# A change to a kernel

A Trainium2 kernel in raw Bass. Each change is traced through the code before it is run; then its result is given, and at the end why.

## The inputs

From the reference program:

~~~python
D_MODEL = 1024
BATCH = 1
SEQ = 1024
DEPTH = 1
GRID_W = 64
CTX_LEN = 256
D_MIX = D_MODEL
HG_WIDTH = D_MIX // 2
HG_HEAD_DIM = 128
HG_HEADS = HG_WIDTH // HG_HEAD_DIM
HG_EXPAND = 128
HG_KDIM = HG_HEADS * HG_EXPAND
POOL_WIDTH = D_MIX - HG_WIDTH
POOL_WINDOWS = (2, 4, 8, 16)
POOL_GROUP = POOL_WIDTH // len(POOL_WINDOWS)
IN_COLS = 2 * HG_KDIM + HG_KDIM + 2 * HG_WIDTH + POOL_WIDTH
CHUNK = 64
N_EXPERTS = 32
TOP_K = 4
D_FF = D_MODEL
SWIGLU_LIMIT = 7.0
SWIGLU_ALPHA = 1.702
MOE_BLOCK = 128
EPS = 1e-6
kernel_name = "hybrid_hgrn2_pool_moe_dit_block"
_drawn_inputs = setup_inputs
def setup_inputs(seed: int = 0) -> dict:
    key = jax.random.key(seed)
    ks = jax.random.split(key, 26)
    L, D, E, F = DEPTH, D_MODEL, N_EXPERTS, D_FF
    nrm = lambda k, s, sc: jax.random.normal(k, s, jnp.float32) * sc
    return {
        "x": nrm(ks[0], (BATCH, SEQ, D), 1.0),
        "c": nrm(ks[1], (BATCH, D), 1.0),
        "ctx": nrm(ks[2], (BATCH, CTX_LEN, D), 1.0),
        "c_ctx": nrm(ks[3], (D,), 1.0),
        "w_ada": nrm(ks[4], (L, D, 6 * D), 0.5 / math.sqrt(D)),
        "b_ada": nrm(ks[5], (L, 6 * D), 0.02),
        "g_pre_mix": 1.0 + nrm(ks[6], (L, D), 0.02),
        "g_post_mix": 1.0 + nrm(ks[7], (L, D), 0.02),
        "g_pre_ffn": 1.0 + nrm(ks[8], (L, D), 0.02),
        "g_post_ffn": 1.0 + nrm(ks[9], (L, D), 0.02),
        "w_in": nrm(ks[10], (L, D, IN_COLS), 1.0 / math.sqrt(D)),
        "w_out": nrm(ks[11], (L, D_MIX, D), 1.0 / math.sqrt(D_MIX)),
        "hgrn_lb_logits": nrm(ks[12], (L + 1, 2, HG_KDIM), 0.1),
        "hgrn_norm": 1.0 + nrm(ks[13], (L, HG_WIDTH), 0.02),
        "pool_w": nrm(ks[14], (L, len(POOL_WINDOWS), POOL_GROUP, POOL_GROUP), 1.0 / math.sqrt(POOL_GROUP)),
        "pool_scale": 1.0 + nrm(ks[15], (L, POOL_WIDTH), 0.1),
        "w_router": nrm(ks[16], (L, D, E), 1.0 / math.sqrt(D)),
        "b_router": nrm(ks[17], (L, E), 0.01),
        "w_gate": nrm(ks[18], (L, E, D, F), 1.0 / math.sqrt(D)),
        "b_gate": nrm(ks[19], (L, E, F), 0.01),
        "w_up": nrm(ks[20], (L, E, D, F), 1.0 / math.sqrt(D)),
        "b_up": nrm(ks[21], (L, E, F), 0.01),
        "w_down": nrm(ks[22], (L, E, F, D), 1.0 / math.sqrt(F)),
        "b_down": nrm(ks[23], (L, E, D), 0.01),
    }
def setup_inputs(seed=0):
    import zlib
    import numpy as np
    out = dict(_drawn_inputs(seed))
    spreads = {}
    factors = {'ctx': 6.955,
     'c_ctx': 8.0,
     'g_pre_mix': 3.838,
     'g_post_mix': 3.349,
     'g_post_ffn': 8.0,
     'hgrn_lb_logits': 8.0,
     'hgrn_norm': 5.713,
     'b_router': 3.001,
     'b_gate': 8.0,
     'b_up': 8.0,
     'b_down': 8.0}
    for name, (base, spread) in spreads.items():
        noise = np.random.default_rng([zlib.crc32(name.encode()), seed]).standard_normal(out[name].shape)
        drawn = base * np.exp(spread * noise) if base else spread * noise
        out[name] = __import__('jax').numpy.asarray(drawn.astype(out[name].dtype))
    for name, factor in factors.items():
        out[name] = (out[name] * factor).astype(out[name].dtype)
    return out
~~~

## The kernel

This version passes the check below. Parts that the changes do not touch are left out, as marked.

~~~python
from contextlib import ExitStack
import concourse.bass as bass
from concourse import mybir
ALU = mybir.AluOpType
ACT = mybir.ActivationFunctionType
AX_X = mybir.AxisListType.X
F32 = mybir.dt.float32
BF16 = mybir.dt.bfloat16
U32 = mybir.dt.uint32
I32 = mybir.dt.int32
P = 128
KIB = 1024
# ... lines 13 to 15 left out
TOP_K = 4
# ... lines 17 to 20 left out
BLOCK = 128
HALF_BLOCK = 64
FAR = 8192.0
def hybrid_block_kernel(nc, x, c, ctx_tok, c_ctx, w_ada, b_ada, g_pre_mix, g_post_mix, g_pre_ffn,
                        g_post_ffn, w_in, w_out, lb_logits, hgrn_norm, pool_w, pool_scale, w_router,
                        b_router, w_gate, b_gate, w_up, b_up, w_down, b_down, out):
    SEQ, D = x.shape[1], x.shape[2]
    CTX = ctx_tok.shape[1]
    KT = D // P
    TL, TC = SEQ // P, CTX // P
# ... lines 31 to 33 left out
    NE = w_router.shape[2]
# ... lines 35 to 37 left out
    ITEMS = NE + TOP_K * SEQ // BLOCK - 1
    NTAB = ITEMS + 5
# ... lines 40 to 42 left out
    with ExitStack() as st:
        def sem(name):
            return st.enter_context(nc.semaphore(name))
        def region(lo, hi):
            at = [16512 + int(lo * KIB)]
            def take(name, *shape, dt=F32, parts=P):
                n = 2 if dt == BF16 else 4
                for s in shape:
                    n *= s
                t = nc.alloc_sbuf_tensor_at(name, [parts, *shape], dt, offset=at[0])
                at[0] += (n + 31) // 32 * 32
                assert at[0] <= 16512 + hi * KIB, name
                return t
            return take
        ps = st.enter_context(nc.psum_tensor("ps", [P, 8, 512], F32))
        xn_dram = nc.dram_tensor("xn_rows", [SEQ, D], F32).ap()
        y_dram = nc.dram_tensor("y_rows", [SEQ + 2 * P, D], F32).ap()
        y_halves = y_dram.rearrange("r (h c) -> (r h) c", h=2)
        hxT = region(0, 40)("hxT", KT, TOK)
        vec_rows = region(0, 1)("vec_rows", P, parts=120)
        mixT = region(40, 72)("mixT", 2 * HEADS, SEQ)
        box = [region(48, 56)("box0", 2048), region(132, 140)("box1", 2048)]
        r = region(141, 165)
        ring = [r(f"w_ring{s}", KT, QW) for s in range(3)]
        r = region(108, 140)
        ring += [r(f"w_first{s}", KT, QW) for s in range(4)]
        r = region(165, 189)
        ring += [r(f"w_first{s}", KT, QW) for s in range(4, 7)]
        diag_t = region(141, 149)("diag_t", 2 * KT, P)
        r = region(64, 108)
        x_all, junk = r("x_all", NT, D), r("junk", D)
        r = region(72, 108)
        Qd = [r("q_fwd", SEQ)[:], r("q_bwd", SEQ)[:]]
        Kd = [r("k_fwd", TOK)[:], r("k_bwd", TOK)[:]]
        Fd = [r("f_fwd", TOK)[:], r("f_bwd", TOK)[:]]
        q_s, o_tok = r("q_sig", SEQ), r("o_tok", TL, P)
        r = region(108, 132)
# ... lines 80 to 82 left out
        q_raw = r("q_raw", SEQ)
        r = region(165, 191)
# ... lines 85 to 87 left out
        pw_sb = region(191, 193)("pw_sb", NG, P)
        wo_sb = region(0, 32)("w_out", KT, D)
        x1 = region(108, 140)("x1", TL, D)
        r = region(141, 165)
        hx2T = [r("hx2T0", KT, P), r("hx2T1", KT, P)]
        xn_t = [r("xn0", D), r("xn1", D)]
# ... lines 94 to 118 stand in the diff
        sel, oh_gu, oh_d = r("sel", TL, BLOCK, dt=BF16), r("oh_gu", P, dt=BF16), r("oh_d", P, dt=BF16)
        w_tab, sidx_tab = r("w_tab", NTAB), r("sidx_tab", NTAB, 2, dt=U32)
        r = region(141, 157)
        xg, xT, h_sb, hT = r("xg", D), r("xT", KT, BLOCK), r("h_sb", D), r("hT", KT, BLOCK)
        r = region(161, 181)
        gate_sb, up_sb, sig_sb, _, yrow = (r(n, D) for n in ("gate_sb", "up_sb", "sig_sb", "gap", "yrow"))
        r = region(189, 193)
        pos, rtab = r("pos", TL, NE), r("rtab", TL, NE)
        iota_b, cnt_t = r("iota_b", BLOCK), r("cnt_t", GRID_W)
        r = region(193, 206.84375)
        ident, ones, vecT = r("ident", P), r("ones", P), r("vecT", 120)
# ... lines 130 to 133 left out
        ssq, rs_v, rs_s, rs_t, rstd = (r(n, 40) for n in ("ssq", "rs_v", "rs_s", "rs_t", "rstd"))
        wr_sb, br_sb = r("wr_sb", KT, NE), r("br_sb", NE, parts=1)
        masks = r("masks", 2, LEVELS, P // 2)
        cnt_c, cnt_r = r("cnt_c", NG, GRID_W), r("cnt_r", NG, GRID_H)
        iota_e, upper_bf, ones_bf = r("iota_e", NE), r("upper_bf", P, dt=BF16), r("ones_bf", P, dt=BF16)
        upper_f = r("upper_f", P)
        iota_i = r("iota_i", NTAB)
        posb, tok_f, sidx_f, row_f = r("posb", TL), r("tok_f", 1), r("sidx_f", 1), r("row_f", 1)
        gidx, sidx_cur = r("gidx", 1, dt=U32), r("sidx_cur", 2, dt=U32)
        row_mul, row_add = r("row_mul", 2, 2), r("row_add", 2, 2)
        slot_const, part_e, part_t = r("slot_const", TL, 3), r("part_e", 1), r("part_t", 1)
        spare = r("spare", 1)
        r = region(206.84375, 207.875)
        o_junk = r("o_junk", P)
        slot_ids = region(206.84375, 207.875)("slot_ids", 2, BLOCK)
# ... lines 149 to 248 left out
        vec_in, x_in, misc_in = sem("vec_in"), [sem(f"x_in{k}") for k in range(3)], sem("misc_in")
        ring_in = [sem(f"ring_in{s}") for s in range(len(ring))]
        consts, passed = sem("consts"), sem("passed")
        pool_chain, dve_chain, act_chain = sem("pool_chain"), sem("dve_chain"), sem("act_chain")
        vec_psum, vec_sb, cond_sig, cond_ready, lb_ready = (
            sem(n) for n in ("vec_psum", "vec_sb", "cond_sig", "cond_ready", "lb_ready"))
        lb_diff = sem("lb_diff")
        ada_psum, mod_ready = sem("ada_psum"), sem("mod_ready")
        sq_done, var_ready, root_ready = sem("sq_done"), sem("var_ready"), sem("root_ready")
        xn_ready = sem("xn_ready")
        xt0_psum, xt0_act, xt0_dve = sem("xt0_psum"), sem("xt0_act"), sem("xt0_dve")
        proj_psum, proj_evac = sem("proj_psum"), sem("proj_evac")
        qk_ready, lev_psum, lev_put = sem("qk_ready"), sem("lev_psum"), sem("lev_put")
        diag_psum, diag_put = sem("diag_psum"), sem("diag_put")
        kT_psum, kT_ready, u_psum, state_ready = sem("kT_psum"), sem("kT_ready"), sem("u_psum"), sem("state_ready")
        o_psum, o_ready = sem("o_psum"), sem("o_ready")
        box_used = sem("box_used")
        gated = sem("gated")
        wo_in, x1_in, brow_in = sem("wo_in"), sem("x1_in"), sem("brow_in")
        diag_ready, zeros_set = sem("diag_ready"), sem("zeros_set")
        yx_psum, yx_used, xn2_ready, xt2_psum, xt2_ready = (
# ... lines 270 to 277 stand in the diff
        xg_in, xT_psum, xT_ready = sem("xg_in"), sem("xT_psum"), sem("xT_ready")
        oh_ready, gu_used, gate_ready, gu_evac, sig_ready, h_ready = (
            sem(n) for n in ("oh_ready", "gu_used", "gate_ready", "gu_evac", "sig_ready", "h_ready"))
        hT_psum, hT_ready, d_used, yr_ready = sem("hT_psum"), sem("hT_ready"), sem("d_used"), sem("yr_ready")
        sidx_copied, y_added = sem("sidx_copied"), sem("y_added")
        fin_sq, fin_ready, out_done = (sem(n) for n in ("fin_sq", "fin_ready", "out_done"))
        Y_ZERO = SEQ // P + 2
        W_GATE, W_UP, W_DOWN = (w[0].rearrange("e (k p) n -> e p k n", p=P) for w in (w_gate, w_up, w_down))
        def last_item(eng):
            return eng.value_load(int_n[0:1, 0:1], min_val=NE - 1, max_val=ITEMS - 1)
        def item_expert(eng, m):
            return eng.value_load(int_e[0:1, bass.ds(m, 1)], min_val=0, max_val=NE - 1)
        def item_variant(eng, m):
            return eng.value_load(int_v[0:1, bass.ds(m, 1)], min_val=0, max_val=1)
        def last_item_of(eng, e):
            return eng.value_load(int_last[0:1, bass.ds(e, 1)], min_val=0, max_val=ITEMS - 1)
# ... lines 294 to 303 left out
        def _(sp):
# ... lines 305 to 341 left out
            for part in range(3):
                for m, b in enumerate((b_gate, b_up, b_down)):
                    sp.dma_start(bias_rows[part * NE:(part + 1) * NE, m, :], b[0]).then_inc(brow_in, 16)
# ... lines 345 to 354 left out
            sp.wait_ge(tables, 1)
# ... lines 356 to 371 left out
            sp.dma_start(out[0, (TL - 1) * P:SEQ, :], x1[:, TL - 1, :]).then_inc(out_done, 16)
            sp.wait_ge(out_done, 16 * TL)
        @block.gpsimd
        def _(pool):
            count = [0]
            def link(ins):
                count[0] += 1
                ins.then_inc(pool_chain, 1)
                pool.wait_ge(pool_chain, count[0])
# ... lines 381 to 443 left out
            for g, w in enumerate(WINDOWS):
# ... lines 445 to 482 left out
                G.tensor_tensor(ug, m, ug, ALU.subtract).then_inc(box_used, 1)
# ... lines 484 to 498 left out
            G.tensor_copy(bias_pc[2 * NE:3 * NE], bias_rows[2 * NE:3 * NE]).then_inc(pieces, 1)
            for k in range(2):
                pool.wait_ge(xn2_out[k], 16 * TL // 2)
            pool.wait_ge(tables, 1)
            n_last = last_item(pool)
            def gather(m):
# ... lines 505 to 508 left out
                G.indirect_dma_start(xg[:], None, xn_dram,
                                     bass.IndirectOffsetOnAxis(ap=gidx[:, 0:1], axis=0)).then_inc(xg_in, 16)
# ... lines 511 to 530 left out
        def _(act):
            A = nc.scalar
            count = [0]
            def link(ins):
                count[0] += 1
                ins.then_inc(act_chain, 1)
                act.wait_ge(act_chain, count[0])
            def root(n, lo, hi):
                act.wait_ge(var_ready, n + 1)
                A.activation(rs_s[:, lo:hi], rs_v[:, lo:hi], ACT.Sqrt).then_inc(root_ready, 1)
            act.wait_ge(vec_sb, 1)
            A.activation(sigc[:], vecT[:, V_C:V_C + 2 * KT], ACT.Sigmoid).then_inc(cond_sig, 1)
            act.wait_ge(lb_diff, 1)
            A.activation(lbT[:, 0, :], lbd[:], ACT.Sigmoid)
            A.activation(lbT[:, 1, :], lbd[:], ACT.Sigmoid, scale=-1.0).then_inc(lb_ready, 1)
            def evacuate(us):
                for ui in us:
# ... lines 548 to 550 left out
                    if kind == "a":
# ... lines 552 to 554 left out
                        A.copy(ada_rows[:, ai % 2, :], b[:, 0:QW]).then_inc(proj_evac, 1)
                    elif kind == "v":
# ... lines 557 to 559 left out
                        if t < TL:
                            A.copy(v_tok[:, t, :], b[:, 0:P])
                            A.activation(sig_g[:, t, :], b[:, P:2 * P], ACT.Sigmoid).then_inc(proj_evac, 1)
                        else:
                            A.copy(v_tok[:, t, :], b[:, 0:P]).then_inc(proj_evac, 1)
                    elif kind == "f":
                        h, d, part = a[:3]
# ... lines 567 to 572 left out
                    elif kind == "q":
                        h, _, part = a[:3]
# ... lines 575 to 577 left out
                        A.copy(q_raw[:, part * 512:part * 512 + 512], b).then_inc(proj_evac, 1)
                    elif kind == "u":
                        g, part = a[:2]
                        A.copy(mixT[:, HEADS + g, part * 512:part * 512 + 512], b).then_inc(proj_evac, 1)
# ... lines 582 to 591 left out
                    elif kind == "gain":
                        k, half = a[:2]
                        A.copy(gain[k][:, half * HALF:(half + 1) * HALF], b).then_inc(proj_evac, 1)
            evacuate(range(n_ada_first))
            def squares(k):
                t0, nt, _ = XPARTS[k]
                act.wait_ge(x_in[k], 16)
                for t in range(t0, t0 + nt):
                    ins = A.activation(junk[:], x_all[:, t, :], ACT.Square, accum_out=ssq[:, t:t + 1])
# ... lines 601 to 607 left out
            for g, (k, t0, nt, s) in enumerate(XGROUPS):
                if g == KT:
                    squares(2)
                if g % 2 == 0:
                    act.wait_ge(xt0_psum, g + 1)
                    A.activation(hxT[:, k, t0 * P:(t0 + nt) * P], ps[:, 3 + g % 4, 0:nt * P], ACT.Identity,
# ... lines 614 to 616 left out
            for h in range(HEADS):
# ... lines 618 to 622 left out
                for j, (d, lo, hi) in enumerate(BATCHES):
# ... lines 624 to 626 left out
                    A.copy(kT_sb[j % 2][:, 0:(hi - lo) * P], ps[:, 5, 0:(hi - lo) * P]).then_inc(kT_ready, 1)
                    evacuate(head_units[h][LEVELS + j])
                for half in range(2):
                    act.wait_ge(o_psum, 2 * h + half + 1)
                    for k in range(4):
                        ch = 4 * half + k
                        link(A.activation(o_junk[:], ps[:, 5 + half, k * P:(k + 1) * P], ACT.Square,
                                          accum_out=ssq[:, h * TL + ch:h * TL + ch + 1]))
                    A.copy(o_tok[:, 4 * half:4 * half + 4, :],
# ... lines 636 to 638 left out
            def transposed_tile(t):
                act.wait_ge(xt2_psum, t + 1)
                if t >= 2:
                    act.wait_ge(logit_psum, t - 1)
                for k in range(KT):
# ... lines 644 to 649 stand in the diff
                A.activation(wide_t[:], ps[:, b:b + 2, :].rearrange("p a n -> p (a n)"), ACT.Square,
                             accum_out=ssq[:, 0:1]).then_inc(sq_done, 1)
                root(ROOT_YX + 2 * t, 0, 1)
                act.wait_ge(yx_used, t + 1)
                if t >= 2:
                    act.wait_ge(xn2_out[t % 2], 16 * (t // 2))
                    act.wait_ge(xt2_psum, t - 1)
                A.activation(xn_t[t % 2][:], x1[:, t, :], ACT.Square, accum_out=ssq[:, 0:1]).then_inc(sq_done, 1)
# ... lines 658 to 666 stand in the diff
                    for k in range(4 * half, 4 * half + 4):
                        last = A.activation(xT[:, k, :], ps[:, 6 + half, (k % 4) * P:(k % 4 + 1) * P], ACT.Identity,
                                            bias=mod[:, 3 * KT + k, 0:1], scale=A2[:, k:k + 1])
                last.then_inc(xT_ready, 1)
            def sigmoid(m):
                act.wait_ge(gate_ready, m + 1)
                A.activation(sig_sb[:], gate_sb[:], ACT.Sigmoid, scale=SWIGLU_ALPHA).then_inc(sig_ready, 1)
            def weighted_rows(m):
# ... lines 675 to 678 left out
                A.activation(yrow[:], ps[:, 4:6, :].rearrange("p a n -> p (a n)"), ACT.Copy,
                             scale=w_tab[:, bass.ds(m, 1)]).then_inc(yr_ready, 1)
            act.wait_ge(tables, 1)
# ... lines 682 to 694 left out
            for t in range(TL):
                act.wait_ge(y_in[t % 2], 16 * (t // 2 + 1))
                A.activation(wide_t[:], xn_t[t % 2][:], ACT.Square, accum_out=ssq[:, 0:1]).then_inc(fin_sq, 1)
                root(ROOT_YX + 2 * TL + t, 0, 1)
        @block.vector
        def _(dve):
            V = nc.vector
            count = [0]
            def link(ins):
                count[0] += 1
                ins.then_inc(dve_chain, 1)
                dve.wait_ge(dve_chain, count[0])
            n_root = [0]
            def rsqrt(n, lo, hi, width):
# ... lines 709 to 713 left out
                link(V.reciprocal(rs_s[:, c_], rs_s[:, c_]))
                link(V.tensor_tensor(rs_t[:, c_], rs_s[:, c_], rs_s[:, c_], ALU.mult))
                link(V.tensor_tensor(rs_t[:, c_], rs_t[:, c_], rs_v[:, c_], ALU.mult))
                link(V.tensor_scalar(rs_t[:, c_], rs_t[:, c_], -0.5, 1.5, ALU.mult, ALU.add))
                link(V.tensor_tensor(rstd[:, c_], rs_s[:, c_], rs_t[:, c_], ALU.mult))
# ... lines 719 to 721 left out
            V.tensor_tensor(lbd[:], vecT[:, V_LB:V_LB + 2 * HEADS], vecT[:, V_LB + 2 * HEADS:V_LB + 4 * HEADS],
                            ALU.subtract).then_inc(lb_diff, 1)
# ... lines 724 to 773 left out
            for h in range(HEADS):
# ... lines 775 to 784 left out
                for d in range(2):
                    V.tensor_tensor(Qd[d], q_s[:], Fd[d][:, 0:SEQ], ALU.mult).then_inc(qk_ready, 1)
                if h:
                    gate_head(h - 1)
                for half in range(2):
                    dve.wait_ge(diag_psum, 2 * h + half + 1)
                    V.copy_predicated(att[:, 4 * half:4 * half + 4, :],
                                      ident[:].bitcast(U32).unsqueeze(1).to_broadcast([P, 4, P]),
                                      ps[:, 5 + half, :].rearrange("p (c t) -> p c t", t=P)).then_inc(diag_put, 1)
                dve.wait_ge(diag_put, 2 * h + 2)
                for lv in range(LEVELS):
                    w = 1 << lv
                    nb = P // (2 * w)
                    for d in range(2):
                        dve.wait_ge(lev_psum, 2 * (h * LEVELS + lv) + d + 1)
                        for part in range(2):
                            mk = masks[:, d, lv, :]
                            last = V.copy_predicated(
                                att[:, 4 * part:4 * part + 4, :].rearrange("p c (b two j) -> p c b two j", two=2, j=w
                                                                           )[:, :, :, 1 - d, :],
                                mk.bitcast(U32).rearrange("p (b j) -> p b j", j=w).unsqueeze(1).to_broadcast(
                                    [P, 4, nb, w]),
                                ps[:, 3 + d, part * 256:part * 256 + 256].rearrange("p (c b j) -> p c b j", c=4, j=w))
                        last.then_inc(lev_put, 1)
                        q_half, k_half = (1, 0) if d == 0 else (0, 1)
                        V.tensor_tensor(blocks(Qd[d], w, q_half), blocks(Qd[d], w, q_half),
                                        firsts(Fd[d], w, 1 - q_half, SEQ), ALU.mult)
# ... lines 812 to 838 left out
            link(V.scalar_tensor_tensor(out=A2[:], in0=mod[:, 4 * KT:5 * KT, 0], scalar=1.0,
                                        in1=vecT[:, V_GPF:V_GPF + KT], op0=ALU.add, op1=ALU.mult))
            V.tensor_tensor(diag_t[:], ident[:].unsqueeze(1).to_broadcast([P, 2 * KT, P]),
                            gpost[:].rearrange("p a k -> p (a k)").unsqueeze(2).to_broadcast([P, 2 * KT, P]),
                            ALU.mult).then_inc(diag_ready, 1)
# ... lines 844 to 849 stand in the diff
                rsqrt(ROOT_YX + 2 * t, 0, 1, D)
                yx = ps[:, b:b + 2, :].rearrange("p a n -> p (a n)")
                link(V.scalar_tensor_tensor(out=wide_t[:], in0=yx, scalar=rstd[:, 0:1], in1=gain[0][:],
                                            op0=ALU.mult, op1=ALU.mult))
                V.tensor_tensor(x1[:, t, :], x1[:, t, :], wide_t[:], ALU.add).then_inc(yx_used, 1)
                dve.wait_ge(sq_done, len(XPARTS) + 2 + 2 * t)
                rsqrt(ROOT_YX + 1 + 2 * t, 0, 1, D)
                if t >= 2:
# ... lines 858 to 934 stand in the diff
                e = item_expert(dve, m)
                v = item_variant(dve, m)
                lk(V.tensor_scalar(posb[:], pos[:, :, bass.ds(e, 1)].rearrange("p t o -> p (t o)"),
                                   tab_b[:, bass.ds(m, 1)], None, ALU.subtract))
                V.tensor_tensor(sel[:], slot_ids[:, bass.ds(v, 1), :].to_broadcast([P, TL, BLOCK]),
                                posb[:].unsqueeze(2).to_broadcast([P, TL, BLOCK]), ALU.is_equal
                                ).then_inc(sel_ready, 1)
            def slots(m, lk, first=False):
# ... lines 943 to 948 left out
                lk(V.tensor_reduce(out=tok_f[:], in_=t3[:, 0:2], axis=AX_X, op=ALU.add))
                V.tensor_copy(gidx[:], tok_f[:])
                lk(V.scalar_tensor_tensor(out=sidx_f[:], in0=t3[:, 2:3], scalar=spare[:, 0:1], in1=tok_f[:],
                                          op0=ALU.mult, op1=ALU.subtract))
# ... lines 953 to 958 left out
                V.tensor_reduce(out=w_tab[:, bass.ds(m, 1)],
                                in_=t3[:, 3:RW].rearrange("p (a e) -> p e a", a=3)[:, bass.ds(e, 1), :].rearrange(
                                    "p o a -> p (o a)"), axis=AX_X, op=ALU.add).then_inc(idx_ready, 1)
            def one_hot(out, m):
                return V.tensor_scalar(out[:], part_e[:].to_broadcast([P, P]), tab_e[:, bass.ds(m, 1)], None,
                                       ALU.is_equal)
# ... lines 965 to 1027 left out
        def _(pe):
            T = nc.tensor
            pe.wait_ge(consts, 1)
            pe.wait_ge(vec_in, 160)
            T.transpose(ps[:, 7, 0:120], vec_rows[:], ident[0:120, 0:120]).then_inc(vec_psum, 1)
# ... lines 1033 to 1044 left out
            def run(us):
                for ui in us:
# ... lines 1047 to 1080 left out
                    else:
                        for k in range(KT):
# ... lines 1083 to 1087 left out
                            elif kind == "f":
                                h, d, part = a[:3]
                                lo, hi = ((0, 512), (512, SEQ), (SEQ, TOK))[part]
                                last = T.matmul(b[:, 0:hi - lo], w[:, k, d * P:(d + 1) * P], hxT[:, k, lo:hi], **go)
                            elif kind == "q":
                                part = a[2]
                                last = T.matmul(b, w[:, k, 0:P], hxT[:, k, part * 512:part * 512 + 512], **go)
                            else:
                                g, part = a[:2]
# ... lines 1097 to 1114 left out
            for h in range(HEADS):
# ... lines 1116 to 1125 left out
                for lv in range(LEVELS):
                    w = 1 << lv
                    for d in range(2):
# ... lines 1129 to 1131 left out
                        for ch in range(TL):
                            cs = slice(ch * P, (ch + 1) * P)
                            q = Qd[d][:, cs].rearrange("p (b two j) -> p b two j", two=2, j=w)[:, :, 1 - d, :]
                            last = T.matmul(ps[:, 3 + d, ch * 64:(ch + 1) * 64], Kd[d][:, cs], q,
# ... lines 1136 to 1138 left out
                for j, (d, lo, hi) in enumerate(BATCHES):
# ... lines 1140 to 1143 left out
                    for n in range(lo, hi):
                        ch = SCAN[d][n]
                        last = T.transpose(ps[:, 5, (n - lo) * P:(n - lo + 1) * P], Kd[d][:, ch * P:(ch + 1) * P],
                                           ident[:])
# ... lines 1148 to 1154 left out
                    for n in range(lo, hi):
                        ch = SCAN[d][n]
                        last = T.matmul(ps[:, 6, (n - lo) * P:(n - lo + 1) * P],
# ... lines 1158 to 1162 left out
                for half in range(2):
                    for k in range(4):
                        ch = 4 * half + k
                        o = ps[:, 5 + half, k * P:(k + 1) * P]
                        T.matmul(o, att[:, ch, :], v_tok[:, ch, :], start=True, stop=False)
                        T.matmul(o, Qd[0][:, ch * P:(ch + 1) * P], states[0][:, ch, :], start=False, stop=False)
                        last = T.matmul(o, Qd[1][:, ch * P:(ch + 1) * P], states[1][:, TL - 1 - ch, :],
# ... lines 1170 to 1173 left out
            def yx(t, ks):
                for b in range(2):
                    for k in ks:
                        last = T.matmul(ps[:, YX_BANK[t % 2] + b, :], mixT[:, k, t * P:(t + 1) * P],
                                        wo_sb[:, k, b * 512:b * 512 + 512], start=k == KT - 1, stop=k == HEADS - 1)
# ... lines 1179 to 1185 stand in the diff
                    run(range(window[HEADS + 1], len(units)))
                    pe.wait_ge(proj_evac, len(units))
                    yx(t, K_LATE).then_inc(yx_psum, 1)
                elif t < TL:
                    if t >= 2:
                        pe.wait_ge(yx_used, t - 1)
                    yx(t, K_EARLY + K_LATE).then_inc(yx_psum, 1)
                if 1 <= t <= TL:
                    pe.wait_ge(xn2_ready, t)
                    if t >= 2:
                        pe.wait_ge(xt2_ready, t - 1)
                    for k in range(KT):
# ... lines 1198 to 1217 stand in the diff
                    pe.wait_ge(gu_evac, m - 1)
                apart(pe)
                for t in range(TL):
                    last = T.matmul(ps[:, 3, 0:RW], sel[:, t, :], rtab_bf[:, t, :], start=t == 0, stop=t == TL - 1)
                last.then_inc(sel_psum, 1)
            def rows(m):
# ... lines 1224 to 1227 left out
                for k in range(KT):
                    last = T.transpose(ps[:, 6 + k // 4, (k % 4) * P:(k % 4 + 1) * P], xg[:, k * P:(k + 1) * P],
                                       ident[:])
# ... lines 1231 to 1244 left out
            def whole_gate_up(m, e):
                for b in range(4):
# ... lines 1247 to 1249 left out
                    T.matmul(ps[:, b, :], oh_gu[:], bias_pc[:, b // 2, (b % 2) * 512:(b % 2) * 512 + 512], start=True,
                             stop=False)
                for k in range(KT):
                    pe.wait_ge(gu_in[k], e * 32 + 32)
                    for b in range(4):
                        last = T.matmul(ps[:, b, :], xT[:, k, :], wgt[b // 2][:, k, (b % 2) * 512:(b % 2) * 512 + 512],
                                        start=False, stop=k == KT - 1)
                    last.then_inc(gu_used, 1)
            def small_gate_up(m, e):
                N = HALF_BLOCK
                pe.wait_ge(idx_ready, m + 2)
                apart(pe)
                for w in range(2):
                    for j in range(2):
                        T.matmul(ps[N * j:N * j + N, 2 * w, :], oh_gu[:, 0:N], bias_pc[:, w, j * 512:j * 512 + 512],
                                 start=True, stop=False)
                for k in range(KT):
                    pe.wait_ge(gu_in[k], e * 32 + 32)
                    for w in range(2):
                        for j in range(2):
                            last = T.matmul(ps[N * j:N * j + N, 2 * w, :], xT[:, k, 0:N],
# ... lines 1271 to 1311 left out
            pe.wait_ge(tables, 1)
            n_last = last_item(pe)
            pe.wait_ge(pieces, 1)
# ... lines 1315 to 1349 left out
~~~

## The check

Each version is built for the chip and then run in the instruction-level simulator with its race detector on. The run must end, and the outputs must be finite and agree with the reference within bounds. A version can fail by a data race, a semaphore race, a deadlock, NaN or inf, wrong values, a read of memory that it has not written, or a refusal by the build. The simulator fills memory that was never written with NaN and refuses most reads of bytes that still belong to an earlier tile. The race detector takes semaphore waits and drains, with what follows from them, as order. Queue order serves between TensorE's matmuls and transposes, except in the row-tile case below; on another engine it does not order a compute instruction's write after an earlier compute instruction's read, whatever the distance. It also counts as data races, when nothing orders them, two engines on one PSUM bank and 32-partition quadrant, reads included; two matmuls from different row tiles of one tiling mode into one bank and quadrant; and two Pool instructions in which different Q7 cores both read or both write the same 16 partitions, the cores being counted from each operand's start partition. A wait on an engine's compute instruction covers its earlier compute instructions. Most reads of SBUF or PSUM bytes last written under another tensor's name are refused, padding included.

## Change 1, to the kernel above

~~~diff
--- before.py
+++ after.py
@@ -94,25 +94,23 @@
         gain = [None, r("gain_ffn", D)]
         gain[0] = r("gain_mix", D)
         bias_rows = region(165, 177)("bias_rows", 3, D)
-        r = region(141, 149)
-        item_is = r("item_is", NTAB, NE, dt=BF16)
-        n_before, tab_n, tab_v = (r(n, NTAB) for n in ("n_before", "tab_n", "tab_v"))
-        r = region(165, 177)
-        item_cmp = r("item_cmp", NTAB, NE, dt=BF16)
         bias_pc = region(181, 187)("bias_pc", 3, D, dt=BF16)
         rtab_bf = region(187, 189)("rtab_bf", TL, RW, dt=BF16)
         wide_t = region(177, 181)("wide_t", D)
         r = region(64, 72)
-        logit, mask, onehot, wtmp = (r(n, TL, NE) for n in ("logit", "mask", "onehot", "wtmp"))
-        mask_bf = r("mask_bf", TL, NE, dt=BF16)
+        tab_e, tab_b = r("tab_e", NTAB), r("tab_b", NTAB)
+        int_e, int_v = r("int_e", NTAB, dt=I32), r("int_v", NTAB, dt=I32)
+        int_last, int_n = r("int_last", NE, dt=I32), r("int_n", 8, dt=I32)
+        cnt, many, end_e, is_it = r("cnt", NE), r("many", NE, TL), r("end_e", NE), r("is_it", NE)
+        by_e, of_e = r("by_e", 3, NE), r("of_e", 3, NE)
+        of_it, tab_it, first_it = r("of_it", 3), r("tab_it", 3), r("first_it", 2)
+        tab_diag = r("tab_diag", 3, NTAB)
+        r = region(165, 177)
+        logit, mask = r("logit", TL, NE), r("mask", TL, NE)
+        oh_j, wtmp = r("oh_j", TL, NE), r("wtmp", TL, NE)
+        mask_bf, cum_bf = r("mask_bf", TL, NE, dt=BF16), r("cum_bf", TL, NE, dt=BF16)
         w_route, top_v, top_f = r("w_route", TL, TOP_K), r("top_v", TL, 8), r("top_f", TL, 8)
-        top_i = r("top_i", TL, 8, dt=U32)
-        row_t = r("row_t", 3, TL)
-        cnt, blocks_e, end_e = r("cnt", NE), r("blocks_e", NE), r("end_e", NE)
-        start_e, rest_e, small_e = r("start_e", NE), r("rest_e", NE), r("small_e", NE)
-        tab_e, tab_b = r("tab_e", NTAB), r("tab_b", NTAB)
-        int_v = r("int_v", NTAB, dt=I32)
-        int_e, int_last, int_n = r("int_e", NTAB, dt=I32), r("int_last", NE, dt=I32), r("int_n", 8, dt=I32)
+        top_i, w_sum = r("top_i", TL, 8, dt=U32), r("w_sum", TL)
         r = region(0, 64)
         wgt = [r(n, KT, D) for n in ("w_gate_e", "w_up_e")] + [region(72, 104)("w_down_e", KT, D)]
         r = region(104, 108)
@@ -270,8 +268,9 @@
             sem(n) for n in ("yx_psum", "yx_used", "xn2_ready", "xt2_psum", "xt2_ready"))
         xn2_out, y_in = [[sem(f"{n}{k}") for k in range(2)] for n in ("xn2_out", "y_in")]
         logit_psum, pieces = sem("logit_psum"), sem("pieces")
-        top_diff, top_exp, mask_ready, pos_psum, tables = (
-            sem(n) for n in ("top_diff", "top_exp", "mask_ready", "pos_psum", "tables"))
+        top_diff, top_exp, mask_ready, cum_ready, pos_psum = (
+            sem(n) for n in ("top_diff", "top_exp", "mask_ready", "cum_ready", "pos_psum"))
+        diag_tab, tab_psum, tables, logit_read = (sem(n) for n in ("diag_tab", "tab_psum", "tables", "logit_read"))
         gu_in, dn_in = [[sem(f"{m}_in{k}") for k in range(KT)] for m in ("gu", "dn")]
         sel_ready, sel_psum, idx_ready, ids_ready = (
             sem(n) for n in ("sel_ready", "sel_psum", "idx_ready", "ids_ready"))
@@ -644,6 +643,10 @@
                     last = A.activation(hx2T[t % 2][:, k, :], ps[:, 5 + k // 4, (k % 4) * P:(k % 4 + 1) * P],
                                         ACT.Identity, bias=mod[:, 3 * KT + k, 0:1], scale=A2[:, k:k + 1])
                 last.then_inc(xt2_ready, 1)
+            def exponents(t):
+                act.wait_ge(top_diff, t + 1)
+                A.activation(w_route[:, t, :], w_route[:, t, :], ACT.Exp, accum_out=w_sum[:, t:t + 1]
+                             ).then_inc(top_exp, 1)
             for t in range(TL):
                 b = YX_BANK[t % 2]
                 act.wait_ge(yx_psum, t + 1)
@@ -658,9 +661,12 @@
                 root(ROOT_YX + 1 + 2 * t, 0, 1)
                 if t >= 1:
                     transposed_tile(t - 1)
+                if t >= 3:
+                    exponents(t - 3)
+                    A.activation(rs_s[:, 39:40], ones[:, 0:1], ACT.Sqrt)
             transposed_tile(TL - 1)
-            act.wait_ge(top_diff, 1)
-            A.activation(w_route[:], w_route[:], ACT.Exp).then_inc(top_exp, 1)
+            for t in range(TL - 3, TL):
+                exponents(t)
             def rows_transposed(m):
                 for half in range(2):
                     act.wait_ge(xT_psum, m * 2 + (half + 1))
@@ -844,6 +850,43 @@
             gate_head(HEADS - 1)
             dve.wait_ge(proj_evac, len(units))
             dve.wait_ge(x1_in, 16)
+            def choose(t):
+                dve.wait_ge(logit_psum, t + 1)
+                V.tensor_copy(logit[:, t, :], ps[:, 7, t * NE:(t + 1) * NE]).then_inc(logit_read, 1)
+                dve.wait_ge(logit_read, t + 1)
+                link(V.max(top_v[:, t, :], logit[:, t, :]))
+                link(V.max_index(top_i[:, t, :], top_v[:, t, :], logit[:, t, :]))
+                link(V.tensor_copy(top_f[:, t, :], top_i[:, t, :]))
+                link(V.tensor_scalar(mask[:, t, :], iota_e[:], top_f[:, t, 0:1], None, ALU.is_equal))
+                for j in range(1, TOP_K):
+                    link(V.scalar_tensor_tensor(out=mask[:, t, :], in0=iota_e[:], scalar=top_f[:, t, j:j + 1],
+                                                in1=mask[:, t, :], op0=ALU.is_equal, op1=ALU.add))
+                V.tensor_copy(mask_bf[:, t, :], mask[:, t, :]).then_inc(mask_ready, 1)
+                if t:
+                    dve.wait_ge(cum_ready, t)
+                    V.tensor_tensor(cum_bf[:, t, :], cum_bf[:, t - 1, :], mask[:, t, :], ALU.add
+                                    ).then_inc(cum_ready, 1)
+                else:
+                    V.tensor_copy(cum_bf[:, t, :], mask[:, t, :]).then_inc(cum_ready, 1)
+                V.tensor_scalar(w_route[:, t, :], top_v[:, t, 0:TOP_K], top_v[:, t, 0:1], None, ALU.subtract
+                                ).then_inc(top_diff, 1)
+            def weigh(t):
+                dve.wait_ge(top_exp, t + 1)
+                link(V.reciprocal(w_sum[:, t:t + 1], w_sum[:, t:t + 1]))
+                link(V.tensor_scalar(w_route[:, t, :], w_route[:, t, :], w_sum[:, t:t + 1], None, ALU.mult))
+                link(V.tensor_scalar(rtab[:, t, :], iota_e[:], top_f[:, t, 0:1], w_route[:, t, 0:1], ALU.is_equal,
+                                     ALU.mult))
+                for j in range(1, TOP_K):
+                    link(V.tensor_scalar(oh_j[:, t, :], iota_e[:], top_f[:, t, j:j + 1], w_route[:, t, j:j + 1],
+                                         ALU.is_equal, ALU.mult))
+                    link(V.tensor_tensor(rtab[:, t, :], rtab[:, t, :], oh_j[:, t, :], ALU.add))
+                for piece in range(3):
+                    part = rtab_bf[:, t, 3 + piece * NE:3 + (piece + 1) * NE]
+                    link(V.tensor_copy(part, rtab[:, t, :]))
+                    if piece < 2:
+                        link(V.tensor_tensor(rtab[:, t, :], rtab[:, t, :], part, ALU.subtract))
+            dve.wait_ge(pieces, 1)
+            link(V.tensor_copy(rtab_bf[:, :, 0:3], slot_const[:]))
             for t in range(TL):
                 b = YX_BANK[t % 2]
                 dve.wait_ge(sq_done, len(XPARTS) + 1 + 2 * t)
@@ -858,77 +901,54 @@
                     dve.wait_ge(xn2_out[t % 2], 16 * (t // 2))
                     dve.wait_ge(xt2_psum, t - 1)
                 V.tensor_scalar(xn_t[t % 2][:], x1[:, t, :], rstd[:, 0:1], None, ALU.mult).then_inc(xn2_ready, 1)
-            dve.wait_ge(logit_psum, TL)
-            link(V.tensor_copy(logit[:], ps[:, 7, 0:TL * NE].rearrange("p (t e) -> p t e", e=NE)))
-            for t in range(TL):
-                link(V.max(top_v[:, t, :], logit[:, t, :]))
-                link(V.max_index(top_i[:, t, :], top_v[:, t, :], logit[:, t, :]))
-            link(V.tensor_copy(top_f[:], top_i[:]))
-            V.tensor_tensor(w_route[:], top_v[:, :, 0:TOP_K], top_v[:, :, 0:1].to_broadcast([P, TL, TOP_K]),
-                            ALU.subtract).then_inc(top_diff, 1)
-            dve.wait_ge(top_exp, 1)
-            link(V.tensor_reduce(out=row_t[:, 0, :], in_=w_route[:], axis=AX_X, op=ALU.add))
-            link(V.reciprocal(row_t[:, 0, :], row_t[:, 0, :]))
-            link(V.tensor_tensor(w_route[:], w_route[:],
-                                 row_t[:, 0, :].unsqueeze(2).to_broadcast([P, TL, TOP_K]), ALU.mult))
-            link(V.memset(mask[:], 0.0))
-            link(V.memset(rtab[:], 0.0))
-            e_grid = iota_e[:].unsqueeze(1).to_broadcast([P, TL, NE])
-            for j in range(TOP_K):
-                link(V.tensor_tensor(onehot[:], e_grid, top_f[:, :, j:j + 1].to_broadcast([P, TL, NE]), ALU.is_equal))
-                link(V.tensor_tensor(mask[:], mask[:], onehot[:], ALU.add))
-                link(V.tensor_tensor(wtmp[:], onehot[:], w_route[:, :, j:j + 1].to_broadcast([P, TL, NE]), ALU.mult))
-                link(V.tensor_tensor(rtab[:], rtab[:], wtmp[:], ALU.add))
-            V.tensor_copy(mask_bf[:], mask[:]).then_inc(mask_ready, 1)
-            V.tensor_copy(rtab_bf[:, :, 0:3], slot_const[:])
-            for piece in range(3):
-                part = rtab_bf[:, :, 3 + piece * NE:3 + (piece + 1) * NE]
-                link(V.tensor_copy(part, rtab[:]))
-                if piece < 2:
-                    link(V.tensor_tensor(rtab[:], rtab[:], part, ALU.subtract))
-            dve.wait_ge(pos_psum, 1)
+                if t >= 2:
+                    choose(t - 2)
+                if t >= 3:
+                    weigh(t - 3)
+            choose(TL - 2)
+            weigh(TL - 3)
+            choose(TL - 1)
+            weigh(TL - 2)
+            dve.wait_ge(pos_psum, TL + 1)
             link(V.tensor_copy(cnt[:], ps[:, 0, TL * NE:(TL + 1) * NE]))
+            link(V.tensor_tensor(many[:], cnt[:].unsqueeze(2).to_broadcast([P, NE, TL]),
+                                 slot_const[:, :, 1].unsqueeze(1).to_broadcast([P, NE, TL]), ALU.is_gt))
+            link(V.tensor_reduce(out=by_e[:, 1, :], in_=many[:], axis=AX_X, op=ALU.add))
+            link(V.tensor_scalar(by_e[:, 1, :], by_e[:, 1, :], 1.0, None, ALU.max))
+            link(V.tensor_tensor_scan(end_e[:], ones[:, 0:NE], by_e[:, 1, :], 0.0, ALU.mult, ALU.add))
+            link(V.tensor_tensor(by_e[:, 0, :], end_e[:], by_e[:, 1, :], ALU.subtract))
+            link(V.scalar_tensor_tensor(out=by_e[:, 2, :], in0=by_e[:, 1, :], scalar=float(-BLOCK), in1=cnt[:],
+                                        op0=ALU.mult, op1=ALU.add))
+            link(V.tensor_scalar(by_e[:, 2, :], by_e[:, 2, :], float(HALF_BLOCK - BLOCK), None, ALU.is_le))
+            item = slot_const[:, 0, 0:1]
+            link(V.tensor_scalar(is_it[:], end_e[:], item, None, ALU.is_le))
+            link(V.tensor_reduce(out=tab_it[:, 0:1], in_=is_it[:], axis=AX_X, op=ALU.add))
+            link(V.tensor_scalar(tab_it[:, 0:1], tab_it[:, 0:1], float(NE - 1), None, ALU.min))
+            link(V.scalar_tensor_tensor(out=is_it[:], in0=by_e[:, 0, :], scalar=item, in1=is_it[:], op0=ALU.is_le,
+                                        op1=ALU.subtract))
+            link(V.tensor_tensor(of_e[:], by_e[:], is_it[:].unsqueeze(1).to_broadcast([P, 3, NE]), ALU.mult))
+            link(V.tensor_reduce(out=of_it[:], in_=of_e[:], axis=AX_X, op=ALU.add))
+            link(V.tensor_scalar(of_it[:, 0:1], of_it[:, 0:1], -1.0, item, ALU.mult, ALU.add))
+            link(V.tensor_scalar(first_it[:, 0:1], of_it[:, 0:1], 0.0, None, ALU.is_equal))
+            link(V.tensor_tensor(of_it[:, 1:3], of_it[:, 1:3], first_it[:, 0:1].to_broadcast([P, 2]), ALU.mult))
+            link(V.scalar_tensor_tensor(out=of_it[:, 0:1], in0=of_it[:, 0:1], scalar=-1.0, in1=of_it[:, 1:2],
+                                        op0=ALU.add, op1=ALU.add))
+            link(V.tensor_scalar(tab_it[:, 1:2], of_it[:, 0:1], float(BLOCK), None, ALU.mult))
+            link(V.tensor_scalar(tab_it[:, 2:3], of_it[:, 2:3], -1.0, 1.0, ALU.mult, ALU.add))
+            V.tensor_tensor(tab_diag[:], ident[:, 0:NTAB].unsqueeze(1).to_broadcast([P, 3, NTAB]),
+                            tab_it[:].unsqueeze(2).to_broadcast([P, 3, NTAB]), ALU.mult).then_inc(diag_tab, 1)
+            link(V.tensor_scalar(end_e[:], end_e[:], -1.0, None, ALU.add))
+            link(V.tensor_copy(int_last[:], end_e[:]))
+            link(V.tensor_copy(int_n[:, 0:1], end_e[:, NE - 1:NE]))
+            dve.wait_ge(tab_psum, 1)
+            link(V.tensor_copy(int_e[:], ps[:, 1, 0:NTAB]))
+            link(V.tensor_copy(int_v[:], ps[:, 1, 2 * NTAB:3 * NTAB]))
+            link(V.tensor_copy(tab_e[:], ps[:, 1, 0:NTAB]))
+            V.tensor_copy(tab_b[:], ps[:, 1, NTAB:2 * NTAB]).then_inc(tables, 1)
             link(V.scalar_tensor_tensor(out=pos[:], in0=ps[:, 0, 0:TL * NE].rearrange("p (t e) -> p t e", e=NE),
                                         scalar=FAR, in1=mask[:], op0=ALU.add, op1=ALU.mult))
             link(V.tensor_scalar(pos[:], pos[:], -FAR, None, ALU.add))
-            link(V.memset(blocks_e[:], 1.0))
-            for k in range(1, SEQ // BLOCK):
-                link(V.scalar_tensor_tensor(out=blocks_e[:], in0=cnt[:], scalar=float(BLOCK * k), in1=blocks_e[:],
-                                            op0=ALU.is_gt, op1=ALU.add))
-            link(V.tensor_tensor_scan(end_e[:], ones[:, 0:NE], blocks_e[:], 0.0, ALU.mult, ALU.add))
-            dve.wait_ge(logit_psum, TL)
-            link(V.tensor_tensor(start_e[:], end_e[:], blocks_e[:], ALU.subtract))
-            link(V.tensor_scalar(rest_e[:], blocks_e[:], -1.0, float(BLOCK), ALU.add, ALU.mult))
-            link(V.tensor_tensor(small_e[:], cnt[:], rest_e[:], ALU.subtract))
-            link(V.tensor_scalar(small_e[:], small_e[:], float(HALF_BLOCK), None, ALU.is_le))
-            dve.wait_ge(pieces, 1)
-            i_grid = iota_i[:].unsqueeze(2).to_broadcast([P, NTAB, NE])
-            def by_expert(v):
-                return v[:].unsqueeze(1).to_broadcast([P, NTAB, NE])
-            link(V.tensor_tensor(item_cmp[:], i_grid, by_expert(end_e), ALU.is_ge))
-            link(V.tensor_reduce(out=tab_e[:], in_=item_cmp[:], axis=AX_X, op=ALU.add))
-            link(V.tensor_scalar(tab_e[:], tab_e[:], float(NE - 1), None, ALU.min))
-            link(V.tensor_tensor(item_is[:], i_grid, by_expert(start_e), ALU.is_ge))
-            link(V.tensor_tensor(item_is[:], item_is[:], item_cmp[:], ALU.subtract))
-            link(V.tensor_tensor(item_cmp[:], item_is[:], by_expert(start_e), ALU.mult))
-            link(V.tensor_reduce(out=n_before[:], in_=item_cmp[:], axis=AX_X, op=ALU.add))
-            link(V.tensor_tensor(n_before[:], iota_i[:], n_before[:], ALU.subtract))
-            link(V.tensor_scalar(tab_b[:], n_before[:], float(BLOCK), float(-BLOCK), ALU.mult, ALU.add))
-            link(V.tensor_scalar(n_before[:], n_before[:], 0.0, None, ALU.is_equal))
-            link(V.tensor_tensor(item_cmp[:], item_is[:], by_expert(blocks_e), ALU.mult))
-            link(V.tensor_reduce(out=tab_n[:], in_=item_cmp[:], axis=AX_X, op=ALU.add))
-            link(V.tensor_scalar(tab_n[:], tab_n[:], float(BLOCK), None, ALU.mult))
-            link(V.tensor_tensor(tab_n[:], tab_n[:], n_before[:], ALU.mult))
-            link(V.tensor_tensor(tab_b[:], tab_b[:], tab_n[:], ALU.add))
-            link(V.tensor_tensor(item_cmp[:], item_is[:], by_expert(small_e), ALU.mult))
-            link(V.tensor_reduce(out=tab_v[:], in_=item_cmp[:], axis=AX_X, op=ALU.add))
-            link(V.tensor_tensor(tab_v[:], tab_v[:], n_before[:], ALU.mult))
-            link(V.tensor_scalar(tab_v[:], tab_v[:], -1.0, 1.0, ALU.mult, ALU.add))
-            link(V.tensor_copy(int_v[:], tab_v[:]))
-            link(V.tensor_copy(int_e[:], tab_e[:]))
-            link(V.tensor_scalar(end_e[:], end_e[:], -1.0, None, ALU.add))
-            link(V.tensor_copy(int_last[:], end_e[:]))
-            V.tensor_copy(int_n[:, 0:1], end_e[:, NE - 1:NE]).then_inc(tables, 1)
+            weigh(TL - 1)
             dve.wait_ge(tables, 1)
             n_last = last_item(dve)
             def build_sel(m, lk):
@@ -1179,7 +1199,7 @@
                 return last
             K_EARLY, K_LATE = [*range(KT - 1, HEADS - 1, -1), *range(HEADS - 1)], [HEADS - 1]
             pe.wait_ge(wo_in, 16 * KT)
-            for t in range(TL + 2):
+            for t in range(TL + 3):
                 if t == 0:
                     pe.wait_ge(proj_evac, window[HEADS])
                     yx(t, K_EARLY)
@@ -1198,20 +1218,30 @@
                         last = T.transpose(ps[:, 5 + k // 4, (k % 4) * P:(k % 4 + 1) * P],
                                            xn_t[(t - 1) % 2][:, k * P:(k + 1) * P], ident[:])
                     last.then_inc(xt2_psum, 1)
-                if t >= 2:
+                if 2 <= t < TL + 2:
                     pe.wait_ge(xt2_ready, t - 1)
+                    if t >= 3:
+                        pe.wait_ge(logit_read, t - 2)
                     lg = ps[:, 7, (t - 2) * NE:(t - 1) * NE]
                     for k in range(KT):
                         T.matmul(lg, hx2T[t % 2][:, k, :], wr_sb[:, k, :], start=k == 0, stop=False)
                     T.matmul(lg, ones[0:1, :], br_sb[:], start=False, stop=True).then_inc(logit_psum, 1)
-            pe.wait_ge(mask_ready, 1)
-            for t in range(TL):
-                for j in range(t + 1):
-                    T.matmul(ps[:, 0, t * NE:(t + 1) * NE], upper_bf[:] if j == t else ones_bf[:], mask_bf[:, j, :],
-                             start=j == 0, stop=j == t)
-            for t in range(TL):
-                last = T.matmul(ps[:, 0, TL * NE:(TL + 1) * NE], ones_bf[:], mask_bf[:, t, :], start=t == 0, stop=t == TL - 1)
-            last.then_inc(pos_psum, 1)
+                if t >= 3:
+                    p = t - 3
+                    pe.wait_ge(mask_ready, p + 1)
+                    last = T.matmul(ps[:, 0, p * NE:(p + 1) * NE], upper_bf[:], mask_bf[:, p, :], start=True,
+                                    stop=p == 0)
+                    if p:
+                        pe.wait_ge(cum_ready, p)
+                        last = T.matmul(ps[:, 0, p * NE:(p + 1) * NE], ones_bf[:], cum_bf[:, p - 1, :], start=False,
+                                        stop=True)
+                    last.then_inc(pos_psum, 1)
+            pe.wait_ge(cum_ready, TL)
+            T.matmul(ps[:, 0, TL * NE:(TL + 1) * NE], ones_bf[:], cum_bf[:, TL - 1, :], start=True, stop=True
+                     ).then_inc(pos_psum, 1)
+            pe.wait_ge(diag_tab, 1)
+            T.matmul(ps[:, 1, 0:3 * NTAB], ones[:], tab_diag[:].rearrange("p a n -> p (a n)"), start=True, stop=True
+                     ).then_inc(tab_psum, 1)
             def slot_sums(m):
                 pe.wait_ge(sel_ready, m + 1)
                 if not (isinstance(m, int) and m < 2):
~~~

### Trace

1. Hunks in order.
- Allocation: `logit`, `mask`, `mask_bf`, `w_route`, `top_*` move to region(165,177), over `bias_rows`, where `oh_j`, `cum_bf`, `w_sum` are added; new tables (`many`, `by_e`, `tab_diag`) sit in region(64,72), with `int_*`.
- Semaphores: adds `cum_ready`, `diag_tab`, `tab_psum`, `logit_read`.
- ACT: `exponents(t)` per tile with `accum_out=w_sum`; a filler Sqrt into `rs_s[:, 39:40]`.
- DVE: `choose`, `weigh` per tile; `pieces` wait moved up.
- DVE tail: tables built per partition, `tab_diag`, reads of banks 0 and 1, `tables` incremented before `pos` and `weigh(TL-1)`.
- PE: loop to TL+3, `logit_read` wait, position matmuls into bank 0 per tile, table matmul into bank 1.

2. Space. TL=8, NE=32, ITEMS=32+32-1=63, NTAB=68. Region(64,72): 4×288 + 128+32 + cnt 128 + many 1024 + 128+128 + 384×2 + 3×32 + tab_diag 816→832 = 4416 of 8192 bytes. Region(165,177): 4×1024 + 2×512 + 128 + 3×256 + 32 = 6048 of 12288. Both fit. Four more semaphores; the full count cannot be formed.

3. Does the moved routing data overwrite `bias_rows` early? DVE runs `dve.wait_ge(pieces, 1)` before the loop, and `pieces` rides on the printed Pool copy out of `bias_rows[2*NE:3*NE]`, which covers earlier Pool instructions. ACT writes `w_route`, `w_sum` after `top_diff`, which follows that wait. Later reuse by `up_sb` (165-169): the last read of `mask` is the linked `pos` instruction, and `oh_j` (167-168) is last read in linked instructions of `weigh(7)`. The `up_sb` writer is left out.

4. Bank 7. Logits of tile p are written at PE t=p+2, after `logit_read >= t-2` = p, so the copies of tiles 0..p-1 are complete. t=3: waits 1 (tile 0 copied). t=9: waits 7. The copy in `choose(p)` waits `logit_psum >= p+1`, and `dve.wait_ge(logit_read, t+1)` guards its own read-back. Both directions are ordered.

5. Is there a wait cycle? PE t=2: yx(2) needs `yx_used`≥1, transposes need `xn2_ready`≥2, logits 0 need `xt2_ready`≥1 (ACT t=1). DVE t=2 needs `sq_done` from ACT t=2 (`yx_psum`≥3, given at PE t=2) and `xt2_psum`≥1, then `choose(0)` needs `logit_psum`≥1, given at PE t=2. PE t=3: yx(3), transposes need `xn2_ready`≥3 (before `choose(0)`), then `logit_read`≥1 and `mask_ready`≥1 from `choose(0)`. ACT t=3: `transposed_tile(2)` needs `xt2_psum`≥3 and `logit_psum`≥1; `exponents(0)` needs `top_diff`≥1 from DVE t=2. DVE t=3: `choose(1)` needs `logit_psum`≥2 (PE t=3), `weigh(0)` needs `top_exp`≥1 (ACT t=3, which depends only on the first half of DVE t=3). Tail: `choose(6)` needs PE t=8, which needs `xt2_ready`≥7 (ACT t=7); `weigh(5)` needs `exponents(5)`, after `transposed_tile(7)`, which waits `xt2_psum`≥8 and `logit_psum`≥6, both given by then; `choose(7)` needs PE t=9 (`logit_read`≥7, `xt2_ready`≥8). PE t=10: `mask_ready`≥8, `cum_ready`≥7. `pos_psum` gets 8+1=9=TL+1. Every wait is met.

6. Unlinked DVE neighbours in `choose`. `mask_bf`, `cum_bf` read `mask` after its last link. `cum_bf[t]` reads `cum_bf[t-1]` after `cum_ready`≥t. `w_route[t]` reads linked `top_v`; ACT overwrites it after `top_diff`; `weigh` reads after `top_exp`. Each tile uses its own slice, so no write follows an unordered read. The mixed bf16/fp32 add holds counts ≤8, exact in bf16.

7. Filler Sqrt: it writes `rs_s[:, 39:40]` five times on ACT with no increment of its own. Between two such writes lies `root`, and ACT later waits `yx_used`, which follows DVE's `rsqrt` and so `root_ready` of a later ACT instruction; that chain orders them. Earlier column-39 users: `ssq` columns reach h·TL+ch=31 in the printed lines, and loop roots use 0:1. The first write at t=3 follows `yx_used`, which covers earlier DVE reads. It reads `ones`, long since set.

8. Bank 0 during the loop. Does the position matmul at t=3..7 meet yx data? Banks 5,6 hold transposes and 7 logits; yx takes two banks from `YX_BANK[t%2]`. The value of `YX_BANK` is left out, so it cannot be shown whether bank 0 is among them. Projections finish at t=0 (`pe.wait_ge(proj_evac, len(units))`). DVE reads bank 0 only after `pos_psum`≥9. Accumulation: per the Trainium skill, "PSUM — Partial Sum Buffer", `start=True` clears bits, not data, over the bank; each group here (upper, then ones·cum) closes before the next start, so earlier columns survive. Values: upper·mask[p] + ones·cum[p-1] equals the old sum over j≤p.

9. Bank 1. The table matmul, 204 fp32 columns, waits `diag_tab`, incremented after all DVE yx reads; ACT's bank reads precede `sq_done`, which DVE waited on. DVE reads after `tab_psum`. Only DVE reads banks 0 and 1 then. Later `whole_gate_up` writes banks 0-3: PE passes `tables` before the `pos` read of bank 0. It needs `xT_ready`, via gather, `idx_ready`, `sel_psum`, `sel_ready`; `build_sel` follows the linked `pos` on DVE. The waits before its bias matmuls are left out; they use `oh_gu`, which DVE produces after `pos` and signals through `oh_ready`.

10. Early `tables`. SP waits `tables` and then loads weights; `w_down_e` spans 72-104 and `wgt` 0-64, clear of region(64,72) and 165-177. `int_last`, `int_n`, `int_e`, `int_v`, `tab_e` are linked before the increment on `tab_b`. `rtab_bf[7]` is written in `weigh(7)`, before `sel_ready`. Region(64,72) earlier held `mixT` tail, read by yx; DVE writes there after `pos_psum`≥9, later on PE.

11. Values. `many` compares cnt with `slot_const[:, :, 1]`; `item` is `slot_const[:, 0, 0:1]`. Their definition is left out. `tok_f` sums t3 columns 0:2 as the token index, which is consistent with p and 128·t. With those: sum over t=0..7 of (cnt>128t) = ceil(cnt/128), max 1: cnt=0→1, 128→1, 129→2, matching the old 1+Σ. Small flag: cnt-128·blocks ≤ -64 equals cnt-128(blocks-1) ≤ 64. `is_it` = (start≤item) - (end≤item). n_before = item - start; tab_b = 128(n_before-1+blocks·first); variant = 1 - small·first. All agree with the removed code. ones·diag sums over partitions, giving `tab_it` of partition n in column n<68. Entries are small integers or multiples of 128.

12. Operands. All of `first_it[:, 0:1]`, `of_it`, `tab_it` columns and `by_e` rows are written before they are read; `wtmp` and `first_it[:, 1]` are never read. PSUM-to-int32 copies go through DVE into SBUF, which is legal. The last `of_it` update reads column 1 and writes column 0 in place, linked on both sides. The fp32 matmul has K=128, N=204. Softmax via `accum_out` over four values matches the old reduce.

13. Weighing. No printed line yields a race, cycle or wrong count. The riskiest new accesses are the in-loop bank 7 read, closed by `pe.wait_ge(logit_read, t - 2)`, and the reuse of `bias_rows`, closed by `dve.wait_ge(pieces, 1)`. Open items are `YX_BANK` against bank 0, the `slot_const` columns and the waits after the earlier `tables`; a fault there would most likely show as a race. The forecast is a pass.

Verdict before the run: it passes the check (chance of passing: 66 in 100).

### Result

The version passed the check.

## Why change 1 passed

A near version failed with a data race:

~~~text
PsumBankConflict: PSUM bank conflict (core 0): PE WRITE(ps) and the earlier DVE READ(ps) both use PSUM bank 7, partitions 0-31, and nothing orders them: the earlier instruction is DVE instruction #550 and engine PE is only synchronized with DVE instructions through #549.
Prior Instruction I-2822 : DVE TensorCopy wait:S[logit_psum]>=1 out=[dt.float32@logit_116_set:[[256, 128], [1, 32]]] in=[dt.float32@ps_set+3584:[[4096, 128], [1, 32]]]  update:S[dve_chain]++1
[cut]
~~~

From that version to this one:

~~~diff
--- before.py
+++ after.py
@@ -271,5 +271,5 @@
         top_diff, top_exp, mask_ready, cum_ready, pos_psum = (
             sem(n) for n in ("top_diff", "top_exp", "mask_ready", "cum_ready", "pos_psum"))
-        diag_tab, tab_psum, tables = sem("diag_tab"), sem("tab_psum"), sem("tables")
+        diag_tab, tab_psum, tables, logit_read = (sem(n) for n in ("diag_tab", "tab_psum", "tables", "logit_read"))
         gu_in, dn_in = [[sem(f"{m}_in{k}") for k in range(KT)] for m in ("gu", "dn")]
         sel_ready, sel_psum, idx_ready, ids_ready = (
@@ -853,5 +853,6 @@
             def choose(t):
                 dve.wait_ge(logit_psum, t + 1)
-                link(V.tensor_copy(logit[:, t, :], ps[:, 7, t * NE:(t + 1) * NE]))
+                V.tensor_copy(logit[:, t, :], ps[:, 7, t * NE:(t + 1) * NE]).then_inc(logit_read, 1)
+                dve.wait_ge(logit_read, t + 1)
                 link(V.max(top_v[:, t, :], logit[:, t, :]))
                 link(V.max_index(top_i[:, t, :], top_v[:, t, :], logit[:, t, :]))
@@ -1220,4 +1221,6 @@
                 if 2 <= t < TL + 2:
                     pe.wait_ge(xt2_ready, t - 1)
+                    if t >= 3:
+                        pe.wait_ge(logit_read, t - 2)
                     lg = ps[:, 7, (t - 2) * NE:(t - 1) * NE]
                     for k in range(KT):
~~~

The riskiest place is PSUM bank 7. The change moves the read of the logits into the loop, so DVE's `V.tensor_copy(logit[:, t, :], ps[:, 7, t * NE:(t + 1) * NE])` for one tile runs while PE goes on to write the next tile's 32 columns of the same bank. The rule is in the check and in the Trainium skill, "PSUM — Partial Sum Buffer": two engines must be kept apart per bank and quadrant, even on disjoint columns.

The near version signalled the copy only on `dve_chain`, which its message shows (`update:S[dve_chain]++1` on I-2822). PE does not wait on that semaphore in the printed lines, and was synchronized through DVE #549 while the copy was #550. That fits `xn2_ready`, incremented just before `choose`. The message does not name the PE instruction; it is likely the logit matmul, since at PE `t=3` it follows `xn2_ready >= 3` and `choose(0)` comes right after that increment.

This version puts `.then_inc(logit_read, 1)` on the copy and adds `pe.wait_ge(logit_read, t - 2)`: 1 at `t=3`, 7 at `t=9`. `dve.wait_ge(logit_read, t + 1)` replaces the dropped `link`. The kernel before the change needed neither, because it read the logits out of bank 7 once, after `dve.wait_ge(logit_psum, TL)`. The skill page reports a collision error and wrong reads for such pairs on trn2; this kernel on a chip: not run.

The trace in hindsight. The forecast was right. Step 4 decided it, running `logit_read >= t-2` for `t=3` and `t=9` and closing both directions of bank 7; the near version failed exactly there. Among the steps that rested on left-out lines: 3 (the `up_sb` writer, and which `bias_rows` copies precede `pieces`), 7 (users of column 39), 8 (`YX_BANK`), 9 (waits before the bias matmuls), 10 (what SP loads after `tables`) and 11, which inferred the `slot_const` columns from `tok_f`. The simulator pass settles those doubts for the check: no race on banks 0 and 1, none after the earlier `tables`, and outputs within bounds. It settles nothing about the chip.

To carry over. When a PSUM read moves from after a loop into the loop, check that the next matmul into that bank is ordered after the read, for example by a wait on a semaphore carried by the read or by a later compute instruction of the reading engine. Disjoint columns of one bank and quadrant do not keep two engines apart.
